# A change to a kernel

A Trainium2 kernel in Tile for eight cores. Each change is traced through the code before it is run; then its result is given, and at the end why.

## The inputs

From the reference program:

~~~python
D_MODEL = 1024
BATCH = 1
SEQ = 2048
DEPTH = 1
GRID_W = 64
N_HEADS = 8
N_KV_HEADS = 2
HEAD_DIM = 64
GQA_GROUP = N_HEADS // N_KV_HEADS
ATTN_WIDTH = N_HEADS * HEAD_DIM
KV_WIDTH = N_KV_HEADS * HEAD_DIM
LRU_WIDTH = D_MODEL - ATTN_WIDTH
LRU_BLOCKS = 8
LRU_BLOCK = LRU_WIDTH // LRU_BLOCKS
LRU_C = 8.0
LRU_CONV_W = 4
D_FF = 3 * D_MODEL
FFN_CONV_W = 3
Q_BLOCK = 128
ROPE_THETA = 10000.0
EPS = 1e-6
IN_WIDTH = ATTN_WIDTH + 2 * KV_WIDTH + 2 * LRU_WIDTH
kernel_name = "hymba_attn_rglru_convffn_encoder"
_drawn_inputs = setup_float32
def setup_float32(seed: int = 0) -> dict:
    key = jax.random.key(0)
    ks = jax.random.split(key, 32)
    f32 = jnp.float32
    def nrm(k, shape, scale):
        return jax.random.normal(k, shape, f32) * scale
    def gain(k, shape):
        return 1.0 + 0.02 * jax.random.normal(k, shape, f32)
    def lam_init(k):
        u = jax.random.uniform(k, (DEPTH, LRU_WIDTH), f32, 0.9, 0.999)
        a = u ** (1.0 / LRU_C)
        return jnp.log(a) - jnp.log1p(-a)
    L = DEPTH
    return {
        "x": jax.random.normal(ks[0], (BATCH, SEQ, D_MODEL), f32),
        "norm1_g": gain(ks[1], (L, D_MODEL)),
        "w_in": nrm(ks[2], (L, D_MODEL, IN_WIDTH), D_MODEL ** -0.5),
        "q_norm_g": gain(ks[3], (L, HEAD_DIM)),
        "k_norm_g": gain(ks[4], (L, HEAD_DIM)),
        "lru_conv_w": nrm(ks[5], (L, LRU_CONV_W, LRU_WIDTH), LRU_CONV_W ** -0.5),
        "lru_conv_b": nrm(ks[6], (L, LRU_WIDTH), 0.01),
        "wa_f": nrm(ks[7], (L, LRU_BLOCKS, LRU_BLOCK, LRU_BLOCK), LRU_BLOCK ** -0.5),
        "ba_f": nrm(ks[8], (L, LRU_BLOCKS, LRU_BLOCK), 0.01),
        "wx_f": nrm(ks[9], (L, LRU_BLOCKS, LRU_BLOCK, LRU_BLOCK), LRU_BLOCK ** -0.5),
        "bx_f": nrm(ks[10], (L, LRU_BLOCKS, LRU_BLOCK), 0.01),
        "lam_f": lam_init(ks[11]),
        "wa_b": nrm(ks[12], (L, LRU_BLOCKS, LRU_BLOCK, LRU_BLOCK), LRU_BLOCK ** -0.5),
        "ba_b": nrm(ks[13], (L, LRU_BLOCKS, LRU_BLOCK), 0.01),
        "wx_b": nrm(ks[14], (L, LRU_BLOCKS, LRU_BLOCK, LRU_BLOCK), LRU_BLOCK ** -0.5),
        "bx_b": nrm(ks[15], (L, LRU_BLOCKS, LRU_BLOCK), 0.01),
        "lam_b": lam_init(ks[16]),
        "w_out": nrm(ks[17], (L, D_MODEL, D_MODEL), D_MODEL ** -0.5),
        "norm2_g": gain(ks[18], (L, D_MODEL)),
        "w_up": nrm(ks[19], (L, D_MODEL, 2 * D_FF), D_MODEL ** -0.5),
        "up_conv_w": nrm(ks[20], (L, FFN_CONV_W, 2 * D_FF), FFN_CONV_W ** -0.5),
        "up_conv_b": nrm(ks[21], (L, 2 * D_FF), 0.01),
        "w_down": nrm(ks[22], (L, D_FF, D_MODEL), D_FF ** -0.5),
        "final_g": gain(ks[23], (D_MODEL,)),
    }
def setup_float32(seed=0):
    import zlib
    import numpy as np
    out = dict(_drawn_inputs(seed))
    spreads = {}
    factors = {'norm1_g': 4.126,
     'q_norm_g': 8.0,
     'k_norm_g': 8.0,
     'ba_f': 43.027,
     'bx_f': 40.27,
     'ba_b': 47.772,
     'bx_b': 43.629,
     'norm2_g': 11.763,
     'up_conv_b': 22.38,
     'final_g': 8.447}
    for name, (base, spread) in spreads.items():
        noise = np.random.default_rng([zlib.crc32(name.encode()), seed]).standard_normal(out[name].shape)
        drawn = base * np.exp(spread * noise) if base else spread * noise
        out[name] = __import__('jax').numpy.asarray(drawn.astype(out[name].dtype))
    for name, factor in factors.items():
        out[name] = (out[name] * factor).astype(out[name].dtype)
    return out
def setup_inputs():
    return {k: jnp.asarray(v).astype(jnp.bfloat16) for k, v in setup_float32(0).items()}
~~~

## The kernel

This version passes the check below. Parts that the changes do not touch are left out, as marked.

~~~python
import numpy as np
import concourse.bass as bass
import concourse.tile as tile
from concourse import mybir
from concourse.libnrt import PhysicalAddress, logical_to_physical_core_id
from concourse.masks import make_identity
from concourse.replica_groups import get_dma_mask_from_physical
F32, BF = mybir.dt.float32, mybir.dt.bfloat16
ACT = mybir.ActivationFunctionType
ALU = mybir.AluOpType
AX = mybir.AxisListType
EPS = 1e-6
GROUPS = [list(range(8))]
def input_shard_spec():
    eight = ("core_a", "core_b", "hbm")
    spec = {"lru_conv_w": (None, None, eight), "lru_conv_b": (None, eight)}
    for s in "fb":
        for n in ("wa_", "wx_"):
            spec[n + s] = (None, eight, None, None)
        for n in ("ba_", "bx_"):
            spec[n + s] = (None, eight, None)
        spec["lam_" + s] = (None, eight)
    return spec
def _rope_tables():
# ... lines 25 to 27 left out
    for half, pos in enumerate((t // 64, t % 64)):
        ang = pos.astype(np.float32)[:, None] * inv[None, :].astype(np.float32)
        o = half * 32
        cos[:, o:o + 16] = cos[:, o + 16:o + 32] = np.cos(ang)
        sin[:, o:o + 16], sin[:, o + 16:o + 32] = -np.sin(ang), np.sin(ang)
    return np.concatenate([cos, sin], axis=1)
# ... lines 34 to 45 left out
def _engine_masks(peers):
    for per in (4, 2, 1):
        free, got = 0xFFFF, {}
        for p in sorted(peers, key=lambda p: bin(p.mask).count("1")):
            m = 0
            for e in range(16):
                if (free & p.mask) >> e & 1 and bin(m).count("1") < per:
# ... lines 53 to 55 left out
        if all(bin(m).count("1") == per for m in got.values()):
            return got, per
    raise AssertionError("no engines")
def _exchange(tc, cc, sem, group_of, src_of, dst_of, acquire):
    for arm in tc.SwitchCoreId([mybir.EngineType.Pool], n=256):
        me = arm.logical % 8
        ranks = group_of(me)
        peers = [_Peer(arm, r) for r in ranks]
        masks, per = _engine_masks(peers)
        cc.remote_dma_fused([
            bass.RemoteDMATransfer(
                dma_engine_mask=masks[p.rank],
                pieces=[([src], [bass.Dst(dst, rid=p.rid, pnc=p.pnc, write_sem=sem.sem)])
                        for src, dst in zip(src_of(k), dst_of(ranks.index(me)))])
            for k, p in enumerate(peers)])
        cc.wait_inc(sem, per * len(ranks), acquire=acquire)
def _gather_to_0(tc, cc, sem, src, dst_of, acquire):
    for arm in tc.SwitchCoreId([mybir.EngineType.Pool], n=256):
        me = arm.logical % 8
        p = _Peer(arm, 0)
        cc.remote_dma_fused([bass.RemoteDMATransfer(
            dma_engine_mask=p.mask, srcs=[src],
            dsts=[bass.Dst(dst_of(me), rid=p.rid, pnc=p.pnc, write_sem=sem.sem)])])
        if me == 0:
# ... lines 80 to 84 left out
            cc.wait_inc(sem, n, acquire=acquire)
def kernel(tc, ins, outs):
# ... lines 87 to 92 left out
    x2d, w_in2, w_out2 = ins["x"][0], ins["w_in"][0], ins["w_out"][0]
    w_up2, w_down2 = ins["w_up"][0], ins["w_down"][0]
    from contextlib import ExitStack
    with ExitStack() as st:
        const = st.enter_context(tc.tile_pool(name="const", bufs=1))
        wts = st.enter_context(tc.tile_pool(name="wts", bufs=1))
# ... lines 99 to 101 left out
        exq = pst.enter_context(tc.tile_pool(name="exq", bufs=3, space=P))
        smp = pst.enter_context(tc.tile_pool(name="smp", bufs=1, space=P))
        smt = smp.tile([128, 4, 128], F32, name="smt")
        sm_next = [0]
        def mx():
            return mxp.tile([128, 1024], F32, name="mx")
        def ex(dt=F32):
            return exq.tile([128, 512 if dt == F32 else 1024], dt, name="ex")
        def sm(shape):
            i = sm_next[0] % 4
            sm_next[0] += 1
            return smt[0:shape[0], i, 0:shape[1]]
        w_out_sb = wts.tile([128, 8, 1024], BF, name="w_out_sb")
        xres = wts.tile([128, 2, 1024], BF, name="xres")
        xhrow = wts.tile([32, 128], BF, name="xhrow")
        fgb = wts.tile([128, 1024], BF, name="fgb")
        mixT = wts.tile([128, 2050], BF, name="mixT")
        rcv2 = [wts.tile([128, 8, 130], BF, name=f"rcv2_{h}") for h in range(2)]
        w_up_sb, w_dn = [], []
        def chunk(j):
            pool = st.enter_context(tc.tile_pool(name=f"chunk{j}", bufs=1, reuse_waits="tile"))
            w_up_sb.append(pool.tile([128, 2, 8, 768], BF, name=f"w_up{j}"))
            w_dn.append(pool.tile([128, 6, 1024], BF, name=f"w_dn{j}"))
        def load_chunk(j):
            for e in range(2):
                c0 = j * 768 + e * 3072
                nc.sync.dma_start(out=w_up_sb[j][:, e], in_=w_up2[:, c0:c0 + 768].rearrange("(k p) c -> p k c", p=128))
            nc.sync.dma_start(out=w_dn[j][:], in_=w_down2[j * 768:j * 768 + 768].rearrange("(i p) d -> p i d", p=128))
# ... lines 130 to 139 stand in the diff
        ptp = attx.enter_context(tc.tile_pool(name="ptp", bufs=24, side="right"))
        ph1 = ExitStack()
        p1 = ph1.enter_context(tc.tile_pool(name="p1", bufs=1, side="right"))
        x_sb = p1.tile([128, 4, 1024], BF, name="x_sb")
        wq_sb = p1.tile([128, 8, 384], BF, name="wq_sb")
        wl_sb = p1.tile([128, 8, 512], BF, name="wl_sb")
        r0 = pid % 4 * 512
        for a in range(4):
            nc.sync.dma_start(out=x_sb[:, a], in_=x2d[bass.ds(r0 + a * 128, 128), :])
# ... lines 149 to 154 stand in the diff
        g2 = p1.tile([128, 2, 64], BF, name="g2")
        grow = const.tile([8, 128], BF, name="grow")
        grow2 = const.tile([8, 128], BF, name="grow2")
        crow = const.tile([96, 2, 128], BF, name="crow")
        lpr = const.tile([128, 4], BF, name="lp")
        wd = const.tile([64, 4], BF, name="wd")
        mask = const.tile([128, 4], F32, name="mask")
        bda = const.tile([128, 128], BF, name="bda")
        bdx = const.tile([128, 128], BF, name="bdx")
        nc.vector.memset(bda[:], 0.0)
        nc.vector.memset(bdx[:], 0.0)
        nc.scalar.dma_start(out=grow[:], in_=ins["norm1_g"][0].rearrange("(k p) -> k p", p=128))
        nc.scalar.dma_start(out=g2[:, 0], in_=ins["q_norm_g"][0:1, :].partition_broadcast(128))
        nc.scalar.dma_start(out=g2[:, 1], in_=ins["k_norm_g"][0:1, :].partition_broadcast(128))
        nc.sync.dma_start(out=rope[:], in_=rope_c[bass.ds(r0, 512), :].rearrange("(a p) d -> p a d", p=128))
        load_in(wq_sb, 0, 256, pid // 4 * 256)
# ... lines 171 to 185 stand in the diff
        nc.vector.memset(eps_t[:], EPS)
        mhalf = const.tile([128, 2], F32, name="mhalf")
        nc.vector.memset(mhalf[:], -0.5)
        ones_f = const.tile([128, 128], F32, name="ones_f")
        nc.vector.memset(ones_f[:], 1.0)
        gT = const.tile([128, 16], F32, name="gT")
# ... lines 192 to 197 stand in the diff
        nc.vector.tensor_copy(wdf[:], wd[:])
        la = const.tile([128, 4], F32, name="la")
        nc.scalar.activation(la[:, 0:1], lpf[:, 2:3], ACT.Abs)
        nc.scalar.activation(la[:, 1:2], la[:, 0:1], ACT.Exp, scale=-1.0)
        nc.scalar.activation(la[:, 2:3], la[:, 1:2], ACT.Ln, bias=1.0)
        nc.vector.scalar_tensor_tensor(la[:, 3:4], lpf[:, 2:3], 0.0, la[:, 2:3], op0=ALU.min, op1=ALU.subtract)
        cl = const.tile([128, 4], F32, name="cl")
        nc.vector.tensor_scalar(cl[:, 0:1], la[:, 3:4], 4.0, None, op0=ALU.mult)
        nc.vector.tensor_scalar(cl[:, 1:2], la[:, 3:4], 8.0, None, op0=ALU.mult)
        nc.vector.tensor_scalar(cl[:, 2:4], lpf[:, 0:2], 0.5, None, op0=ALU.mult)
        lnh = const.tile([128, 1], F32, name="lnh")
        nc.vector.memset(lnh[:], float(np.log(0.5)))
        dg = const.tile([64, 4, 128], BF, name="dg")
        for j in range(4):
            for h in range(2):
                nc.vector.tensor_scalar(dg[:, j, h * 64:h * 64 + 64], ident[0:64, 0:64], wdf[:, j:j + 1], None, op0=ALU.mult)
        sel = const.tile([128, 2, 128], BF, name="sel")
# ... lines 215 to 311 stand in the diff
            nc.sync.dma_start(out=crow[(j % 2) * 48:(j % 2) * 48 + 48, j // 2], in_=src.rearrange("(k p) -> k p", p=128))
        gate(w_out_sb[0:1, 0, 0:1])
        gate(w_out_sb[64:65, 0, 0:1])
        for h in range(2):
            nc.sync.dma_start(out=w_out_sb[h * 64:h * 64 + 64], in_=w_out2[h * 512:h * 512 + 512].rearrange("(r p) d -> p r d", p=64))
        for h in range(2):
            gate(xres[0:1, h, 0:1])
            nc.sync.dma_start(out=xres[:, h], in_=x2d[bass.ds(pid * 128 + h * 1024, 128), :])
        for e in range(2):
            gate(w_up_sb[0][0:1, e, 0, 0:1])
        gate(w_dn[0][0:1, 0, 0:1])
        load_chunk(0)
        chunk(1)
        for e in range(2):
            gate(w_up_sb[1][0:1, e, 0, 0:1])
        gate(w_dn[1][0:1, 0, 0:1])
        load_chunk(1)
        for h in range(2):
            base = gpid * 128 + h * 1024
            for e, row in enumerate(((base + 2047) % 2048, (base + 128) % 2048)):
                nc.gpsimd.dma_start(out=xhrow[(h * 2 + e) * 8:(h * 2 + e) * 8 + 8], in_=x2d[bass.ds(row, 1), :].rearrange("o (k p) -> (o k) p", p=128))
        nc.gpsimd.dma_start(out=mask[:], in_=mask_c[bass.ds(gpid, 1), :].partition_broadcast(128))
        nc.gpsimd.dma_start(out=fgb[:], in_=ins["final_g"][None, :].partition_broadcast(128))
        ET = mybir.EngineType
        ms = ExitStack()
# ... lines 337 to 343 stand in the diff
        Aa = lpool.tile([128, 2048], F32, name="A")
        R = lpool.tile([128, 2048], F32, name="R")
        U = lpool.tile([128, 2048], F32, name="U")
        I_ = lpool.tile([128, 2048], BF, name="I_")
        H = lpool.tile([128, 2048], BF, name="H")
        Hb = H[:, ::-1]
        nc.gpsimd.memset(xrp[:, 0:2], 0.0)
        nc.gpsimd.memset(xrp[:, 2050:2052], 0.0)
        nc.gpsimd.tensor_copy(xrp[:, 2:2050].rearrange("p (r t) -> p r t", r=4), rcvl[0:64])
        def hs(hh):
# ... lines 354 to 378 stand in the diff
        def lru_mult(hh):
            nc.scalar.activation(R[:, hs(hh)], R[:, hs(hh)], ACT.Ln, scale=-1.0, bias=1.0)
            nc.scalar.activation(R[:, hs(hh)], R[:, hs(hh)], ACT.Exp, scale=0.5, bias=lnh[:])
            if hh == 0:
                nc.gpsimd.memset(R[:, 0:1], 0.5)
# ... lines 384 to 430 stand in the diff
                nc.tensor.matmul(po, pt[:, o + q * 128:o + q * 128 + 128], vaug[:, kt], start=(kt == 0), stop=(kt == 15))
            rc = ap2.tile([128, 1], F32, name="rc")
# ... lines 433 to 503 stand in the diff
        load_chunk(2)
        attx.close()
        pst.close()
        chunk(3)
        load_chunk(3)
        pdp = st.enter_context(tc.tile_pool(name="pdp", bufs=1, space=P, reuse_waits="tile"))
        pup = st.enter_context(tc.tile_pool(name="pup", bufs=4, space=P, reuse_waits="tile"))
        pmp = st.enter_context(tc.tile_pool(name="pmp", bufs=2, space=P, reuse_waits="tile"))
        def misc(shape, dt=F32):
            return pmp.tile(list(shape), dt, name="misc")
        pg2 = misc([128, 8], BF)
        nc.tensor.transpose(pg2[:], grow2[:], ident[0:8, 0:8])
        nc.vector.tensor_copy(gT[:, 8:16], pg2[:])
        cT = const.tile([128, 2, 96], F32, name="cT")
        for j in range(2):
            pc = misc([128, 96], BF)
            nc.tensor.transpose(pc[:], crow[:, j], ident[0:96, 0:96])
            nc.vector.tensor_copy(cT[:, j], pc[:])
        xhalo = const.tile([128, 2, 2, 8], BF, name="xhalo")
        pxh = misc([128, 32], BF)
        nc.tensor.transpose(pxh[:], xhrow[:], ident[0:32, 0:32])
        nc.vector.tensor_copy(xhalo[:].rearrange("p h e k -> p (h e k)"), pxh[:])
        ff = st.enter_context(tc.tile_pool(name="ff", bufs=1, side="right"))
        ff3 = st.enter_context(tc.tile_pool(name="ff3", bufs=4, side="right"))
        h2T = [ff.tile([128, 8, 130], BF, name=f"h2T{h}") for h in range(2)]
        x1 = [ff.tile([128, 1024], F32, name=f"x1{h}") for h in range(2)]
        fin = [ff.tile([128, 1024], BF, name=f"fin{h}") for h in range(2)]
        def inv_rms(src, junk, tag):
            ss = ff.tile([128, 1], F32, name=tag)
            nc.scalar.activation(junk, src, ACT.Square, accum_out=ss[:])
            nc.gpsimd.tensor_scalar(ss[:], ss[:], 1.0 / 1024, EPS, op0=ALU.mult, op1=ALU.add)
            nc.gpsimd.tensor_tensor(ss[:], ss[:], mhalf[:, 0:1], op=ALU.pow)
            return ss
        def project(h):
            rc = rcv2[h]
            for n in range(2):
                px = misc([128, 512])
                for r in range(8):
                    nc.tensor.matmul(px[:], rc[:, r, 1:129], w_out_sb[:, r, n * 512:n * 512 + 512], start=(r == 0), stop=(r == 7))
                nc.vector.tensor_tensor(x1[h][:, n * 512:n * 512 + 512], px[:], xres[:, h, n * 512:n * 512 + 512], op=ALU.add)
# ... lines 544 to 549 left out
            nc.vector.tensor_tensor(xh[:], pha[:].rearrange("p d e -> p e d"), xhalo[:, h], op=ALU.add)
            sqh = ff.tile([128, 16], F32, name=f"sqh{h}")
            nc.vector.tensor_tensor(sqh[:], xh[:].rearrange("p e d -> p (e d)"), xh[:].rearrange("p e d -> p (e d)"), op=ALU.mult)
# ... lines 553 to 555 left out
            nc.vector.tensor_reduce(rh[:], psh[:].rearrange("p (e d) -> p e d", e=2), axis=AX.X, op=ALU.add)
            nc.gpsimd.tensor_scalar(rh[:], rh[:], 1.0 / 1024, EPS, op0=ALU.mult, op1=ALU.add)
            nc.gpsimd.tensor_tensor(rh[:], rh[:], mhalf[:], op=ALU.pow)
            nc.vector.tensor_scalar(fin[h][:], x1[h][:], ss[:], None, op0=ALU.mult)
            pt = misc([128, 8, 128], BF)
            for k in range(8):
                nc.tensor.transpose(pt[:, k], fin[h][:, k * 128:k * 128 + 128], ident[:])
            nc.vector.tensor_tensor(h2T[h][:, :, 1:129], pt[:], gT[:, 8:16, None].to_broadcast([128, 8, 128]), op=ALU.mult)
            nc.vector.tensor_tensor(rh[:], rh[:], mask[:, h * 2:h * 2 + 2], op=ALU.mult)
            for e in range(2):
                nc.vector.scalar_tensor_tensor(h2T[h][:, :, e * 129], xh[:, e], rh[:, e:e + 1], gT[:, 8:16], op0=ALU.mult, op1=ALU.mult)
        def ffn(h, hooks):
            pd = pdp.tile([128, 1024], F32, name="pd")
            live = {}
            def up(i):
                pu = pup.tile([128, 2, 256], F32, name="pu")
                us = []
                for e in range(2):
                    for k in range(8):
                        nc.tensor.matmul(pu[:, e, 0:130], w_up_sb[i // 6][:, e, k, (i % 6) * 128:(i % 6) * 128 + 128], h2T[h][:, k], start=(k == 0), stop=(k == 7))
                    us.append(pu[:, e, 0:130])
                ys = []
                for e in range(2):
# ... lines 579 to 581 left out
                    nc.scalar.activation(y[:], u[:, 1:129], ACT.Identity, scale=cT[:, 0, 48 + f:49 + f], bias=cT[:, 1, 48 + f:49 + f])
                    ys.append(y)
                for e in range(2):
                    f = e * 24 + i
                    u, y = us[e], ys[e]
                    nc.vector.scalar_tensor_tensor(y[:], u[:, 0:128], cT[:, 0, f:f + 1], y[:], op0=ALU.mult, op1=ALU.add)
                    yb = ff3.tile([128, 128], BF, name=f"yb{e}")
                    nc.vector.scalar_tensor_tensor(yb[:], u[:, 2:130], cT[:, 1, f:f + 1], y[:], op0=ALU.mult, op1=ALU.add)
                    live[i, e] = yb
            def act(i):
                gg = ff3.tile([128, 128], BF, name="gg")
                nc.scalar.activation(gg[:], live[i, 0][:], ACT.Gelu_apprx_tanh)
                gm = ff3.tile([128, 128], BF, name="gm")
                nc.vector.tensor_tensor(gm[:], gg[:], live[i, 1][:], op=ALU.mult)
                live[i, "g"] = gm
            def down(i):
                for n in range(2):
                    nc.tensor.matmul(pd[:, n * 512:n * 512 + 512], live[i, "g"][:], w_dn[i // 6][:, i % 6, n * 512:n * 512 + 512], start=(i == 0), stop=(i == 23))
# ... lines 600 to 611 left out
            nc.vector.tensor_tensor(x2[:], pd[:], x1[h][:], op=ALU.add)
            ss = inv_rms(x2[:], fin[h][:], f"ssf{h}")
            nc.vector.scalar_tensor_tensor(fin[h][:], x2[:], ss[:], fgb[:], op0=ALU.mult, op1=ALU.mult)
        def gather(h, gat):
            with tc.collective(replica_groups=GROUPS, shared_outs=[gat], sems=1, stream=f"gather{h}") as cc:
                _gather_to_0(tc, cc, cc.sems[0], fin[h][:], lambda me: gat[:, me], [gat])
# ... lines 618 to 624 left out
~~~

## The check

Each version is built for the chip and then run in the instruction-level simulator with its race detector on. The run must end, and the outputs must be finite and agree with the reference within bounds. A version can fail by a data race, a semaphore race, a deadlock, NaN or inf, wrong values, a read of memory that it has not written, or a refusal by the build. The simulator fills memory that was never written with NaN and refuses most reads of bytes that still belong to an earlier tile. Tile gives a tile its slot at its first write; tiles of one tag take their slots in the order in which the code first writes them, while other ready work may be reordered; a deadlock over slots is found when the kernel is built.

## Change 1, to the kernel above

~~~diff
--- before.py
+++ after.py
@@ -130,10 +130,12 @@
         chunk(0)
         attx = ExitStack()
         att = attx.enter_context(tc.tile_pool(name="att", bufs=1, side="right"))
-        rcvq = att.tile([128, 4, 1280], BF, name="rcvq")
-        rcvl = att.tile([128, 4, 512], BF, name="rcvl")
         qaug = att.tile([65, 2048], BF, name="qaug")
         kaug = att.tile([65, 2048], BF, name="kaug")
+        qx = att.tile([128, 2048], BF, name="qx")
+        kx = att.tile([128, 2052], BF, name="kx")
+        rcvv = att.tile([128, 4, 256], BF, name="rcvv")
+        rcvl = att.tile([128, 4, 512], BF, name="rcvl")
         vaug = att.tile([128, 16, 65], BF, name="vaug")
         mcol = att.tile([128, 16], BF, name="mcol")
         ap2 = attx.enter_context(tc.tile_pool(name="ap2", bufs=2, side="right"))
@@ -149,6 +151,11 @@
         def load_in(dst, c0, n, src):
             nc.sync.dma_start(out=dst[:, :, c0:c0 + n], in_=w_in2[:, bass.ds(src, n)].rearrange("(k p) c -> p k c", p=128))
         nc.scalar.preload_act_table_set("natural_log_exp_and_others")
+        warm = const.tile([128, 512], BF, name="warm")
+        nc.vector.memset(warm[:], 0.0)
+        pw = ex()
+        for i in range(22):
+            nc.tensor.matmul(pw[:], warm[:, 0:128], warm[:], start=True, stop=True)
         ident = const.tile([128, 128], BF, name="ident")
         make_identity(nc, ident[:])
         rope = p1.tile([128, 4, 128], F32, name="rope")
@@ -171,15 +178,6 @@
         load_in(wq_sb, 256, 64, 512 + pid // 4 * 64)
         load_in(wq_sb, 320, 64, 640 + pid // 4 * 64)
         nc.sync.dma_start(out=grow2[:], in_=ins["norm2_g"][0].rearrange("(k p) -> k p", p=128))
-        for h, t in enumerate("fb"):
-            pr = slice(h * 64, h * 64 + 64)
-            nc.gpsimd.dma_start(out=lpr[pr, 2:3], in_=ins["lam_" + t][0:1, :].rearrange("o p -> p o"))
-            nc.gpsimd.dma_start(out=lpr[pr, 0:1], in_=ins["ba_" + t][0].rearrange("o p -> p o"))
-            nc.gpsimd.dma_start(out=lpr[pr, 1:2], in_=ins["bx_" + t][0].rearrange("o p -> p o"))
-            nc.gpsimd.dma_start(out=lpr[pr, 3:4], in_=ins["lru_conv_b"][0:1, :].rearrange("o p -> p o"))
-            nc.sync.dma_start(out=bda[pr, pr], in_=ins["wa_" + t][0, 0])
-            nc.sync.dma_start(out=bdx[pr, pr], in_=ins["wx_" + t][0, 0])
-        nc.sync.dma_start(out=wd[:], in_=ins["lru_conv_w"][0].rearrange("j p -> p j"))
         load_in(wl_sb, 0, 256, 768 + pid // 4 * 256)
         load_in(wl_sb, 256, 256, 1280 + pid // 4 * 256)
         eps_t = const.tile([128, 1], F32, name="eps_t")
@@ -192,6 +190,80 @@
         pg = sm([128, 8])
         nc.tensor.matmul(pg, grow[:], ident[0:8, 0:8], start=True, stop=True)
         nc.vector.tensor_copy(gT[:, 0:8], pg)
+        CSs = p1.tile([128, 4, 2, 2, 64], F32, name="CSs")
+        CS = p1.tile([128, 4, 2, 320], F32, name="CS")
+        g2s = p1.tile([128, 2, 64], BF, name="g2s")
+        nc.gpsimd.tensor_scalar(g2[:, 0], g2[:, 0], 0.125, None, op0=ALU.mult)
+        nc.gpsimd.tensor_copy(g2s[:].rearrange("p w (u v i) -> p (w u) v i", v=2, i=16),
+                              g2[:].rearrange("p w (u v i) -> p (w u) v i", v=2, i=16)[:, :, ::-1])
+        for w in range(2):
+            nc.gpsimd.tensor_tensor(CSs[:, :, 0, w], rope[:, :, 0:64], g2[:, w, None].to_broadcast([128, 4, 64]), op=ALU.mult)
+            nc.gpsimd.tensor_tensor(CSs[:, :, 1, w], rope[:, :, 64:128], g2s[:, w, None].to_broadcast([128, 4, 64]), op=ALU.mult)
+        for a in range(4):
+            for c in range(2):
+                nc.gpsimd.tensor_copy(CS[:, a, c, 0:256].rearrange("p (h d) -> p h d", d=64), CSs[:, a, c, 0, None].to_broadcast([128, 4, 64]))
+                nc.gpsimd.tensor_copy(CS[:, a, c, 256:320], CSs[:, a, c, 1])
+        for h, t in enumerate("fb"):
+            pr = slice(h * 64, h * 64 + 64)
+            nc.gpsimd.dma_start(out=lpr[pr, 2:3], in_=ins["lam_" + t][0:1, :].rearrange("o p -> p o"))
+            nc.gpsimd.dma_start(out=lpr[pr, 0:1], in_=ins["ba_" + t][0].rearrange("o p -> p o"))
+            nc.gpsimd.dma_start(out=lpr[pr, 1:2], in_=ins["bx_" + t][0].rearrange("o p -> p o"))
+            nc.gpsimd.dma_start(out=lpr[pr, 3:4], in_=ins["lru_conv_b"][0:1, :].rearrange("o p -> p o"))
+            nc.sync.dma_start(out=bda[pr, pr], in_=ins["wa_" + t][0, 0])
+            nc.sync.dma_start(out=bdx[pr, pr], in_=ins["wx_" + t][0, 0])
+        nc.sync.dma_start(out=wd[:], in_=ins["lru_conv_w"][0].rearrange("j p -> p j"))
+        ss1 = p1.tile([128, 4], F32, name="ss1")
+        rs1 = p1.tile([128, 4], F32, name="rs1")
+        h_sb = p1.tile([128, 4, 1024], BF, name="h_sb")
+        hT = p1.tile([128, 8, 512], BF, name="hT")
+        for a in range(4):
+            if a % 2:
+                nc.vector.scalar_tensor_tensor(h_sb[:, a], x_sb[:, a], 1.0, x_sb[:, a], op0=ALU.mult, op1=ALU.mult, accum_out=ss1[:, a:a + 1])
+            else:
+                nc.scalar.activation(h_sb[:, a], x_sb[:, a], ACT.Square, accum_out=ss1[:, a:a + 1])
+        for a in range(4):
+            nc.scalar.activation(rs1[:, a:a + 1], ss1[:, a:a + 1], ACT.Ln, scale=1.0 / 1024, bias=eps_t[:])
+            nc.scalar.activation(rs1[:, a:a + 1], rs1[:, a:a + 1], ACT.Exp, scale=-0.5)
+            nc.vector.tensor_scalar(h_sb[:, a], x_sb[:, a], rs1[:, a:a + 1], None, op0=ALU.mult)
+        for kp in range(4):
+            pT = ex(BF)
+            for e in range(2):
+                k = kp * 2 + e
+                for a in range(4):
+                    nc.tensor.transpose(pT[:, e * 512 + a * 128:e * 512 + a * 128 + 128], h_sb[:, a, k * 128:k * 128 + 128], ident[:])
+            nc.scalar.activation(hT[:, kp * 2], pT[:, 0:512], ACT.Copy, scale=gT[:, kp * 2:kp * 2 + 1])
+            nc.vector.tensor_scalar(hT[:, kp * 2 + 1], pT[:, 512:1024], gT[:, kp * 2 + 1:kp * 2 + 2], None, op0=ALU.mult)
+        sndq = p1.tile([64, 4, 512], BF, name="sndq")
+        sndk = p1.tile([64, 512], BF, name="sndk")
+        sndv = p1.tile([128, 256], BF, name="sndv")
+        sndl = p1.tile([128, 4, 512], BF, name="sndl")
+        t1 = p1.tile([128, 4, 320], F32, name="t1")
+        t2 = p1.tile([128, 4, 320], F32, name="t2")
+        sq = p1.tile([128, 4, 320], F32, name="sq")
+        ssh = p1.tile([128, 4, 5], F32, name="ssh")
+        qk = p1.tile([128, 4, 5, 64], BF, name="qk")
+        for ap in range(2):
+            pz = mx()
+            for a in (ap * 2, ap * 2 + 1):
+                z = pz[:, a % 2 * 512:a % 2 * 512 + 384]
+                for k in range(8):
+                    nc.tensor.matmul(z, hT[:, k, a * 128:a * 128 + 128], wq_sb[:, k], start=(k == 0), stop=(k == 7))
+                nc.scalar.activation(sq[:, a], z[:, 0:320], ACT.Square)
+                nc.scalar.copy(sndv[:, a * 64:a * 64 + 64], z[:, 320:384])
+                nc.vector.tensor_reduce(ssh[:, a], sq[:, a].rearrange("p (h d) -> p h d", d=64), axis=AX.X, op=ALU.add)
+                nc.scalar.activation(ssh[:, a], ssh[:, a], ACT.Ln, scale=1.0 / 64, bias=eps_t[:])
+                nc.scalar.activation(ssh[:, a], ssh[:, a], ACT.Exp, scale=-0.5)
+                nc.vector.tensor_tensor(t1[:, a], z[:, 0:320], CS[:, a, 0], op=ALU.mult)
+                nc.vector.tensor_tensor(t2[:, a].rearrange("p (h v i) -> p h v i", v=2, i=16),
+                                        z[:, 0:320].rearrange("p (h v i) -> p h v i", v=2, i=16)[:, :, ::-1],
+                                        CS[:, a, 1].rearrange("p (h v i) -> p h v i", v=2, i=16), op=ALU.mult)
+                nc.gpsimd.tensor_tensor(t1[:, a], t1[:, a], t2[:, a], op=ALU.add)
+                nc.vector.tensor_tensor(qk[:, a], t1[:, a].rearrange("p (h d) -> p h d", d=64),
+                                        ssh[:, a, :, None].to_broadcast([128, 5, 64]), op=ALU.mult)
+        nc.gpsimd.memset(mixT[:, 0:1], 0.0)
+        nc.gpsimd.memset(mixT[:, 2049:2050], 0.0)
+        nc.gpsimd.memset(kaug[64:65, :], 1.0)
+        nc.gpsimd.memset(vaug[:, :, 64:65], 1.0)
         lpf = const.tile([128, 4], F32, name="lpf")
         nc.vector.tensor_copy(lpf[:], lpr[:])
         wdf = const.tile([64, 4], F32, name="wdf")
@@ -215,97 +287,33 @@
         nc.vector.memset(sel[:], 0.0)
         nc.vector.tensor_copy(sel[0:64, 0, 64:128], ident[0:64, 0:64])
         nc.vector.tensor_copy(sel[64:128, 1, 64:128], ident[64:128, 64:128])
-        CSs = p1.tile([128, 4, 2, 2, 64], F32, name="CSs")
-        CS = p1.tile([128, 4, 2, 320], F32, name="CS")
-        for w in range(2):
-            sc = (0.125, 1.0)[w]
-            nc.vector.scalar_tensor_tensor(CSs[:, :, 0, w], rope[:, :, 0:64], sc, g2[:, w, None].to_broadcast([128, 4, 64]), op0=ALU.mult, op1=ALU.mult)
-            for a in range(4):
-                for e in range(2):
-                    nc.vector.scalar_tensor_tensor(
-                        CSs[:, a, 1, w].rearrange("p (u v i) -> p u v i", u=2, v=2)[:, :, e],
-                        rope[:, a, 64:128].rearrange("p (u v i) -> p u v i", u=2, v=2)[:, :, e], sc,
-                        g2[:, w].rearrange("p (u v i) -> p u v i", u=2, v=2)[:, :, 1 - e], op0=ALU.mult, op1=ALU.mult)
-        for a in range(4):
-            for c in range(2):
-                nc.gpsimd.tensor_copy(CS[:, a, c, 0:256].rearrange("p (h d) -> p h d", d=64), CSs[:, a, c, 0, None].to_broadcast([128, 4, 64]))
-                nc.gpsimd.tensor_copy(CS[:, a, c, 256:320], CSs[:, a, c, 1])
-        ss1 = p1.tile([128, 4], F32, name="ss1")
-        rs1 = p1.tile([128, 4], F32, name="rs1")
-        h_sb = p1.tile([128, 4, 1024], BF, name="h_sb")
-        hT = p1.tile([128, 8, 512], BF, name="hT")
-        for a in range(4):
-            if a % 2:
-                nc.vector.scalar_tensor_tensor(h_sb[:, a], x_sb[:, a], 1.0, x_sb[:, a], op0=ALU.mult, op1=ALU.mult, accum_out=ss1[:, a:a + 1])
-            else:
-                nc.scalar.activation(h_sb[:, a], x_sb[:, a], ACT.Square, accum_out=ss1[:, a:a + 1])
-        for a in range(4):
-            nc.scalar.activation(rs1[:, a:a + 1], ss1[:, a:a + 1], ACT.Ln, scale=1.0 / 1024, bias=eps_t[:])
-            nc.scalar.activation(rs1[:, a:a + 1], rs1[:, a:a + 1], ACT.Exp, scale=-0.5)
-            nc.vector.tensor_scalar(h_sb[:, a], x_sb[:, a], rs1[:, a:a + 1], None, op0=ALU.mult)
-        for kp in range(4):
-            pT = ex(BF)
-            for e in range(2):
-                k = kp * 2 + e
-                for a in range(4):
-                    nc.tensor.transpose(pT[:, e * 512 + a * 128:e * 512 + a * 128 + 128], h_sb[:, a, k * 128:k * 128 + 128], ident[:])
-            nc.scalar.activation(hT[:, kp * 2], pT[:, 0:512], ACT.Copy, scale=gT[:, kp * 2:kp * 2 + 1])
-            nc.vector.tensor_scalar(hT[:, kp * 2 + 1], pT[:, 512:1024], gT[:, kp * 2 + 1:kp * 2 + 2], None, op0=ALU.mult)
-        sndq = p1.tile([128, 4, 512], BF, name="sndq")
-        sndkv = p1.tile([128, 768], BF, name="sndkv")
-        sndl = p1.tile([128, 4, 512], BF, name="sndl")
-        t1 = p1.tile([128, 4, 320], F32, name="t1")
-        t2 = p1.tile([128, 4, 320], F32, name="t2")
-        sq = p1.tile([128, 4, 320], F32, name="sq")
-        ssh = p1.tile([128, 4, 5], F32, name="ssh")
-        qk = p1.tile([128, 4, 5, 2, 64], BF, name="qk")
-        for ap in range(2):
-            pz = mx()
-            for a in (ap * 2, ap * 2 + 1):
-                z = pz[:, a % 2 * 512:a % 2 * 512 + 384]
-                for k in range(8):
-                    nc.tensor.matmul(z, hT[:, k, a * 128:a * 128 + 128], wq_sb[:, k], start=(k == 0), stop=(k == 7))
-                nc.scalar.activation(sq[:, a], z[:, 0:320], ACT.Square)
-                nc.scalar.copy(sndkv[:, 512 + a * 64:576 + a * 64], z[:, 320:384])
-                nc.vector.tensor_tensor(t1[:, a], z[:, 0:320], CS[:, a, 0], op=ALU.mult)
-                nc.vector.tensor_tensor(t2[:, a].rearrange("p (h v i) -> p h v i", v=2, i=16),
-                                        z[:, 0:320].rearrange("p (h v i) -> p h v i", v=2, i=16)[:, :, ::-1],
-                                        CS[:, a, 1].rearrange("p (h v i) -> p h v i", v=2, i=16), op=ALU.mult)
-                nc.gpsimd.tensor_tensor(t1[:, a], t1[:, a], t2[:, a], op=ALU.add)
-            sl = slice(ap * 2, ap * 2 + 2)
-            nc.vector.tensor_reduce(ssh[:, sl].rearrange("p a h -> p (a h)"), sq[:, sl].rearrange("p a (h d) -> p (a h) d", d=64), axis=AX.X, op=ALU.add)
-            nc.scalar.activation(ssh[:, sl], ssh[:, sl], ACT.Ln, scale=1.0 / 64, bias=eps_t[:])
-            nc.scalar.activation(ssh[:, sl], ssh[:, sl], ACT.Exp, scale=-0.5)
-            for a in (ap * 2, ap * 2 + 1):
-                nc.vector.tensor_tensor(qk[:, a, :, 0], t1[:, a].rearrange("p (h d) -> p h d", d=64),
-                                        ssh[:, a, :, None].to_broadcast([128, 5, 64]), op=ALU.mult)
-                nc.gpsimd.tensor_copy(qk[:, a, :, 1], qk[:, a, :, 0])
-        nc.gpsimd.memset(mixT[:, 0:1], 0.0)
-        nc.gpsimd.memset(mixT[:, 2049:2050], 0.0)
-        nc.gpsimd.memset(kaug[64:65, :], 1.0)
-        nc.gpsimd.memset(vaug[:, :, 64:65], 1.0)
         def half(me):
             return [me // 4 * 4 + k for k in range(4)]
         def xryr(v):
+            px = mx()
             for j in range(2):
-                px = ex()
                 for k in range(8):
-                    nc.tensor.matmul(px[:], wl_sb[:, k, v * 256 + j * 128:v * 256 + j * 128 + 128], hT[:, k], start=(k == 0), stop=(k == 7))
+                    nc.tensor.matmul(px[:, j * 512:j * 512 + 512], wl_sb[:, k, v * 256 + j * 128:v * 256 + j * 128 + 128], hT[:, k], start=(k == 0), stop=(k == 7))
                 for o in range(2):
-                    nc.scalar.copy(sndl[v * 64:v * 64 + 64, j * 2 + o], px[o * 64:o * 64 + 64])
-        with tc.collective(replica_groups=GROUPS, shared_outs=[rcvl[:], rcvq[:]], sems=2, stream="in") as cc:
+                    nc.scalar.copy(sndl[v * 64:v * 64 + 64, j * 2 + o], px[o * 64:o * 64 + 64, j * 512:j * 512 + 512])
+        with tc.collective(replica_groups=GROUPS, shared_outs=[qaug[:], kx[:], rcvv[:], rcvl[:]], sems=2, stream="in") as cc:
+            xryr(0)
             for c in (4, 0, 1, 2, 3):
                 pq = ex(BF)
                 for a in range(4):
-                    nc.tensor.transpose(pq[:, a * 128:a * 128 + 128], qk[:, a, c].rearrange("p e d -> p (e d)"), ident[:])
-                nc.vector.tensor_copy(sndkv[:, 0:512] if c == 4 else sndq[:, c], pq[:, 0:512])
-            _exchange(tc, cc, cc.sems[0], half, lambda k: [sndq[:, k], sndkv[:]], lambda j: [rcvq[:, j, 0:512], rcvq[:, j, 512:1280]], [rcvq[:]])
-            xryr(0)
+                    nc.tensor.transpose(pq[0:64, a * 128:a * 128 + 128], qk[:, a, c], ident[:])
+                if c in (0, 2):
+                    nc.scalar.copy(sndq[:, c], pq[0:64, 0:512])
+                else:
+                    nc.vector.tensor_copy(sndk[:] if c == 4 else sndq[:, c], pq[0:64, 0:512])
+            _exchange(tc, cc, cc.sems[0], half, lambda k: [sndq[:, k], sndk[:], sndv[:]],
+                      lambda j: [qaug[0:64, j * 512:j * 512 + 512], kx[64:128, j * 512:j * 512 + 512], rcvv[:, j]],
+                      [qaug[0:64], kx[64:128, 0:2048], rcvv[:]])
             xryr(1)
             _exchange(tc, cc, cc.sems[1], half, lambda k: [sndl[:, k]], lambda j: [rcvl[:, j]], [rcvl[:]])
         ph1.close()
         def gate(dst):
-            nc.gpsimd.tensor_copy(dst, rcvq[0:1, 0, 0:1])
+            nc.gpsimd.tensor_copy(dst, rcvv[0:1, 0, 0:1])
         gate(crow[0:1, 0, 0:1])
         for j in range(4):
             src = ins["up_conv_w"][0, j] if j < 3 else ins["up_conv_b"][0]
@@ -337,7 +345,7 @@
         ms.enter_context(tc.manual_schedule(engines={ET.PE, ET.Activation, ET.DVE}))
         lr = ExitStack()
         lpool = lr.enter_context(tc.tile_pool(name="lru", bufs=1, side="right"))
-        xrp = lpool.tile([64, 2052], BF, name="xrp")
+        xrp = kx[0:64]
         gy = lpool.tile([128, 2048], BF, name="gy")
         xc = lpool.tile([128, 2048], BF, name="xc")
         xc_rev = xc[64:128, ::-1]
@@ -354,25 +362,23 @@
             return slice(hh * 1024, hh * 1024 + 1024)
         def lru_gelu():
             nc.scalar.activation(gy[64:128], rcvl[64:128].rearrange("p r t -> p (r t)"), ACT.Gelu_apprx_tanh)
-        def lru_conv(hh):
-            pc = mx()
-            for n in range(2):
-                t0 = hh * 1024 + n * 512
-                for j in range(4):
-                    nc.tensor.matmul(pc[:, n * 512:n * 512 + 512], dg[:, j], xrp[:, t0 + j:t0 + j + 512], start=(j == 0), stop=(j == 3))
-            nc.vector.tensor_scalar(xc[0:64, hs(hh)], pc[0:64], lpf[0:64, 3:4], None, op0=ALU.add)
-            nc.scalar.activation(xc_rev[:, hs(hh)], pc[64:128], ACT.Identity, bias=lpf[64:128, 3:4])
-        def lru_gate(hh):
+        def lru_conv(n):
+            pc = ex()
+            t0 = n * 512
+            for j in range(4):
+                nc.tensor.matmul(pc[:], dg[:, j], xrp[:, t0 + j:t0 + j + 512], start=(j == 0), stop=(j == 3))
+            nc.vector.tensor_scalar(xc[0:64, t0:t0 + 512], pc[0:64], lpf[0:64, 3:4], None, op0=ALU.add)
+            nc.scalar.activation(xc_rev[:, t0:t0 + 512], pc[64:128], ACT.Identity, bias=lpf[64:128, 3:4])
+        def lru_gate(n):
             for w, (dst, b) in enumerate(((R, 2), (I_, 3))):
-                pr = mx()
-                for n in range(2):
-                    t0 = hh * 1024 + n * 512
-                    nc.tensor.matmul(pr[:, n * 512:n * 512 + 512], (bda, bdx)[w][:], xc[:, t0:t0 + 512], start=True, stop=True)
-                nc.scalar.activation(dst[:, hs(hh)], pr[:], ACT.Tanh, scale=0.5, bias=cl[:, b:b + 1])
+                pr = ex()
+                t0 = n * 512
+                nc.tensor.matmul(pr[:], (bda, bdx)[w][:], xc[:, t0:t0 + 512], start=True, stop=True)
+                nc.scalar.activation(dst[:, t0:t0 + 512], pr[:], ACT.Tanh, scale=0.5, bias=cl[:, b:b + 1])
         def lru_a(hh):
             nc.scalar.activation(R[:, hs(hh)], R[:, hs(hh)], ACT.Exp, scale=cl[:, 1:2], bias=cl[:, 1:2])
-            nc.vector.tensor_scalar(R[:, hs(hh)], R[:, hs(hh)], 1.0 - 2.0 ** -23, None, op0=ALU.min)
-            nc.vector.tensor_scalar(I_[:, hs(hh)], I_[:, hs(hh)], 1.0, None, op0=ALU.add)
+            nc.gpsimd.tensor_scalar(R[:, hs(hh)], R[:, hs(hh)], 1.0 - 2.0 ** -23, None, op0=ALU.min)
+            nc.gpsimd.tensor_scalar(I_[:, hs(hh)], I_[:, hs(hh)], 1.0, None, op0=ALU.add)
             nc.gpsimd.tensor_tensor(U[:, hs(hh)], I_[:, hs(hh)], xc[:, hs(hh)], op=ALU.mult)
         def lru_a0(hh):
             nc.scalar.activation(Aa[:, hs(hh)], R[:, hs(hh)], ACT.Exp, scale=cl[:, 0:1], bias=cl[:, 0:1])
@@ -384,47 +390,45 @@
             nc.gpsimd.tensor_tensor(U[:, hs(hh)], U[:, hs(hh)], R[:, hs(hh)], op=ALU.mult)
         def lru_scan(hh):
             nc.vector.tensor_tensor_scan(H[:, hs(hh)], Aa[:, hs(hh)], U[:, hs(hh)], H[:, 1023:1024] if hh else 0.0, op0=ALU.mult, op1=ALU.add)
-        def lru_out(hh):
-            ph = mx()
+        def lru_out(n):
+            ph = ex()
+            t0 = n * 512
+            nc.tensor.matmul(ph[:], sel[:, 0], H[:, t0:t0 + 512], start=True, stop=False)
+            nc.tensor.matmul(ph[:], sel[:, 1], Hb[:, t0:t0 + 512], start=False, stop=True)
+            nc.vector.tensor_tensor(mixT[64:128, 1 + t0:513 + t0], ph[64:128], gy[64:128, t0:t0 + 512], op=ALU.mult)
+        nc.gpsimd.tensor_copy(vaug[:, :, 0:64].rearrange("p (r a) d -> p r a d", a=4), rcvv[:].rearrange("p r (a d) -> p r a d", a=4))
+        blocks = [(0, 2), (2, 4), (6, 3), (9, 4), (13, 3)]
+        PTs, live = {}, {}
+        def max_half(i):
+            qt, hh = divmod(i, 2)
+            if hh == 0:
+                live["m2"] = ap2.tile([128, 2], F32, name="m2")
+            ps = mx()
             for n in range(2):
-                t0 = hh * 1024 + n * 512
-                nc.tensor.matmul(ph[:, n * 512:n * 512 + 512], sel[:, 0], H[:, t0:t0 + 512], start=True, stop=False)
-                nc.tensor.matmul(ph[:, n * 512:n * 512 + 512], sel[:, 1], Hb[:, t0:t0 + 512], start=False, stop=True)
-            nc.vector.tensor_tensor(mixT[64:128, 1 + hh * 1024:1025 + hh * 1024], ph[64:128], gy[64:128, hs(hh)], op=ALU.mult)
-        nc.gpsimd.tensor_copy(vaug[:, :, 0:64].rearrange("p (r a) d -> p r a d", a=4), rcvq[:, :, 1024:1280].rearrange("p r (a d) -> p r a d", a=4))
-        def augment():
-            nc.vector.tensor_copy(qaug[0:64].rearrange("p (r t) -> p r t", r=4), rcvq[0:64, :, 0:512])
-            nc.vector.tensor_copy(kaug[0:64].rearrange("p (r t) -> p r t", r=4), rcvq[0:64, :, 512:1024])
-        def max_tile(qt):
-            m2 = ap2.tile([128, 2], F32, name="m2")
-            for hh in range(2):
-                ps = mx()
-                for n in range(2):
-                    rp = slice(n * 64, n * 64 + 64)
-                    nc.tensor.matmul(ps[:, n * 512:n * 512 + 512], rcvq[rp, qt // 4, qt % 4 * 128:qt % 4 * 128 + 128],
-                                     rcvq[rp, hh * 2 + n, 512:1024], start=True, stop=True)
-                nc.vector.tensor_reduce(m2[:, hh:hh + 1], ps[:], axis=AX.X, op=ALU.max)
-            nc.vector.tensor_reduce(mcol[:, qt:qt + 1], m2[:], axis=AX.X, op=ALU.max, negate=True)
+                q, k = ((qaug, kaug), (qx, kx))[n]
+                rp = slice(n * 64, n * 64 + 64)
+                c0 = (hh * 2 + n) * 512
+                nc.tensor.matmul(ps[:, n * 512:n * 512 + 512], q[rp, qt * 128:qt * 128 + 128], k[rp, c0:c0 + 512], start=True, stop=True)
+            nc.vector.tensor_reduce(live["m2"][:, hh:hh + 1], ps[:], axis=AX.X, op=ALU.max)
+            if hh:
+                nc.vector.tensor_reduce(mcol[:, qt:qt + 1], live["m2"][:], axis=AX.X, op=ALU.max, negate=True)
         def max_row(qt):
             pm = sm([1, 128])
             nc.tensor.matmul(pm, mcol[:, qt:qt + 1], ident[:], start=True, stop=True)
             nc.vector.tensor_copy(qaug[64:65, qt * 128:qt * 128 + 128], pm)
-        PTs = {}
-        def exp_part(b, lo, hi):
+        def exp_unit(b, j):
             q0, nq = blocks[b]
             w = nq * 128
             per = 512 // w
-            for k0 in range(lo, hi, per):
-                ps = ex()
-                for i in range(per):
-                    kt = k0 + i
-                    nc.tensor.matmul(ps[:, i * w:i * w + w], kaug[:, kt * 128:kt * 128 + 128], qaug[:, q0 * 128:q0 * 128 + w], start=True, stop=True)
-                pt = ptp.tile([128, 512], BF, name="PT")
-                nc.scalar.activation(pt[:, 0:per * w], ps[:, 0:per * w], ACT.Exp)
-                for i in range(per):
-                    PTs[b, k0 + i] = (pt, i * w)
-        def av_tile(b, q):
-            q0, nq = blocks[b]
+            ps = ex()
+            for i in range(per):
+                kt = j * per + i
+                nc.tensor.matmul(ps[:, i * w:i * w + w], kaug[:, kt * 128:kt * 128 + 128], qaug[:, q0 * 128:q0 * 128 + w], start=True, stop=True)
+            pt = ptp.tile([128, 512], BF, name="PT")
+            nc.scalar.activation(pt[:, 0:per * w], ps[:, 0:per * w], ACT.Exp)
+            for i in range(per):
+                PTs[b, j * per + i] = (pt, i * w)
+        def av_mm(b, q):
             po = sm([128, 65])
             for kt in range(16):
                 pt, o = PTs[b, kt]
@@ -433,71 +437,73 @@
             nc.vector.reciprocal(rc[:], po[:, 64:65])
             ao = ap2.tile([128, 64], BF, name="ao")
             nc.vector.tensor_scalar(ao[:], po[:, 0:64], rc[:], None, op0=ALU.mult)
-            return ao
-        def av_out(b, q, ao):
+            live[b, q] = ao
+        def av_out(b, q):
             pt = sm([64, 128])
-            nc.tensor.matmul(pt, ao[:], ident[:], start=True, stop=True)
+            nc.tensor.matmul(pt, live[b, q][:], ident[:], start=True, stop=True)
             t0 = 1 + (blocks[b][0] + q) * 128
             nc.scalar.copy(mixT[0:64, t0:t0 + 128], pt)
-        def av(b, qs):
-            for q in qs:
-                av_out(b, q, av_tile(b, q))
-        blocks = [(0, 2), (2, 4), (6, 3), (9, 4), (13, 3)]
         def mix_exchange(h, cc):
             _exchange(tc, cc, cc.sems[h], lambda me: list(range(8)),
                       lambda r: [mixT[:, h * 1024 + r * 128:h * 1024 + r * 128 + 130]], lambda j: [rcv2[h][:, j]], [rcv2[h][:]])
-        def M(*qts):
-            for qt in qts:
-                max_tile(qt)
-                if qt:
-                    max_row(qt - 1)
-        M(0, 1, 2)
-        augment()
-        exp_part(0, 0, 8)
-        M(3)
-        exp_part(0, 8, 16)
-        M(4)
-        lru_gelu()
-        lru_conv(0)
-        lru_conv(1)
-        M(5)
-        lru_gate(0)
-        M(6)
-        lru_gate(1)
-        nc.scalar.preload_act_table_set("natural_log_exp_and_others")
-        lru_a0(0)
-        lru_a(0)
-        lru_a0(1)
-        lru_a(1)
-        exp_part(1, 0, 4)
-        M(7)
-        av(0, (0, 1))
-        lru_mult(0)
-        lru_mult(1)
-        exp_part(1, 4, 10)
-        M(8)
-        exp_part(1, 10, 16)
-        M(9)
-        lru_scan(0)
-        exp_part(2, 0, 8)
-        lru_scan(1)
-        av(1, (0, 1, 2, 3))
-        exp_part(2, 8, 16)
-        lru_out(0)
-        lru_out(1)
-        M(10)
-        av(2, (0, 1, 2))
+        def E(b, lo, hi):
+            n = 16 // (512 // (blocks[b][1] * 128))
+            return [(lambda j=j: exp_unit(b, j), b if j == n - 1 else None) for j in range(lo, min(hi, n))]
+        def L(f, *a):
+            return [(lambda: f(*a), None)]
+        work, avq, lag = [], [], []
+        def run_lag():
+            todo, lag[:] = lag[:], []
+            for f in todo:
+                f()
+        def half_slot(h, n_units):
+            if h < 32:
+                max_half(h)
+            run_lag()
+            if h < 32 and h % 2:
+                lag.append(lambda: max_row(h // 2))
+            if avq:
+                bq = avq.pop(0)
+                av_mm(*bq)
+                lag.append(lambda: av_out(*bq))
+            for _ in range(n_units):
+                if work:
+                    f, b = work.pop(0)
+                    f()
+                    if b is not None:
+                        avq.extend((b, q) for q in range(blocks[b][1]))
+        nc.vector.tensor_copy(kaug[0:64], kx[64:128, 0:2048])
+        nc.vector.tensor_copy(qx[64:128], qaug[0:64])
+        for h in range(5):
+            half_slot(h, 0)
+        for n in range(4):
+            work += E(0, 2 * n, 2 * n + 2) + L(lru_conv, n)
+        for h in range(5, 9):
+            half_slot(h, 3)
+        work += L(lru_gelu)
+        for n in range(4):
+            work += L(lru_gate, n)
+        work += L(nc.scalar.preload_act_table_set, "natural_log_exp_and_others")
+        for hh in range(2):
+            work += L(lambda hh=hh: (lru_a0(hh), lru_a(hh)))
+        for h in range(9, 17):
+            half_slot(h, 1)
+        work += E(1, 0, 4) + L(lru_mult, 0) + E(1, 4, 6) + L(lru_mult, 1) + E(1, 6, 10) + L(lru_scan, 0) + E(1, 10, 14)
+        work += L(lru_scan, 1) + E(1, 14, 16) + E(2, 0, 8)
+        for n in range(4):
+            work += L(lru_out, n) + E(2, 8 + 2 * n, 10 + 2 * n)
+        h = 17
+        while work or avq:
+            half_slot(h, 2)
+            h += 1
+        run_lag()
         with tc.collective(replica_groups=GROUPS, shared_outs=[r[:] for r in rcv2], sems=2) as cc:
             mix_exchange(0, cc)
-            M(11, 12, 13)
-            exp_part(3, 0, 8)
-            M(14)
-            exp_part(3, 8, 16)
-            M(15)
-            max_row(15)
-            av(3, (0, 1, 2, 3))
-            exp_part(4, 0, 16)
-            av(4, (0, 1, 2))
+            work += E(3, 0, 16) + E(4, 0, 16)
+            while work or avq or h < 32:
+                half_slot(h, 2)
+                h += 1
+            run_lag()
             mix_exchange(1, cc)
         lr.close()
         chunk(2)
~~~

### Trace

1. Hunks in order.
 - `att` pool: `rcvq` is dropped. `qx` [128,2048], `kx` [128,2052] and `rcvv` [128,4,256] are added, and `qaug` becomes a remote destination.
 - A `warm` tile in `const` and 22 matmuls into `pw`, a tile of tag "ex".
 - The gate-parameter DMAs, `CS`/`CSs`, norm, `hT`, projection and rope blocks move up. `g2` is scaled in place, `g2s` is new, `qk` loses its duplicate axis, and `sndkv` becomes `sndk` plus `sndv`.
 - `xryr` uses `mx()`. `xryr(0)` goes first inside the collective, and three pieces are sent per peer.
 - `gate` reads `rcvv`, and `xrp` becomes `kx[0:64]`.
 - `lru_conv`, `lru_gate` and `lru_out` run per 512 columns in `ex()`. Two ops of `lru_a` go to GpSimd.
 - Attention is driven by `half_slot`, with the queues `work`, `avq` and `lag`.

2. Space while `p1` is open, bytes per partition with 32-byte padding.
 - Left side: printed `const` 6080, `wts` 31072, chunk 0 36864, together 74016.
 - Right side: `att` 24672, `ap2` 384, `ptp` 24576. `p1` is 83616, made of inputs and rope 24832, `CSs`+`CS` 14336, `g2s` and statistics 320, `h_sb`+`hT` 16384, sends 9728, `t1`/`t2`/`sq` 15360, `ssh`+`qk` 2656.
 - The sum is 207264 against about 212992. This pool was larger before: `qk` shrinks by 2560.
 - LRU phase: 110880 + 49632 + 40960 = 201472, which fits.

3. Space at the FFN: does the permanent 1024 bytes of `warm` overflow it?
 - Left with four chunks: 6080 + 31072 + 147456 = 184608, so 28384 remain.
 - Printed `ff`/`ff3` tiles take about 21000: `h2T` 4160, `x1` 8192, `fin` 4096, `yb0`/`yb1`/`gg`/`gm` 4096, and small ones.
 - About 7.3 KiB stay for `y` and `x2`, whose shapes are left out. One fp32 `x2` with bf16 `y` fits. The total cannot be formed, so this stays a residual risk.

4. Is `pw` legal?
 - `nc.vector.memset(warm[:], 0.0)` writes the operand before the first matmul. The output is 512 fp32, one bank. Each matmul has `start=True`, so nothing accumulates.
 - The slot frees after the last matmul, since no reader exists. Three "ex" slots serve later `ex(BF)` tiles.

5. Does the rope scaling match?
 - The old table multiplied sine block e by gain block 1-e, with 0.125 for w=0 only. The new code scales `g2[:, 0]` by 0.125, exact in bf16, before `g2s` is copied with v reversed.
 - For w=0, u=0, v=0, `g2s` holds 0.125*g2[16:32], as required. `CSs[:, :, 1, w]` has shape [128,4,64], like both inputs.
 - GpSimd reads only SBUF here and each partition stays on its own core, so the cross-core hazard of consecutive Pool instructions does not arise.

6. Moved blocks: is any name read before its write?
 - `hT` needs `ident`, `gT` and `eps_t`, all written above. `lpf`, `wdf` and `dg` still follow the moved `lpr` and `wd` loads. The `bda` and `bdx` memsets precede their DMAs.
 - `ssh[:, a]` is reduced per a before Ln and Exp, and `qk[:, a]` is its later consumer. All agree.

7. The exchange.
 - Transposes put [64,128] into `pq[0:64, ...]`; head c goes to `sndq[:, c]`, and c=4 to `sndk`.
 - Pieces for sender j: `sndq[:, k]` [64,512] to `qaug[0:64, j*512..]`, `sndk` to `kx[64:128, j*512..]`, `sndv` [128,256] to `rcvv[:, j]`. For j=3 the columns end at 2048, inside both tiles.
 - Does a third piece change the count? `wait_inc(sem, per * len(ranks))` counts engines per transfer, and a transfer already carried two pieces.
 - `acquire` names the three regions that arrive. Row 64 of `qaug` and `kx[0:64]` receive nothing remotely. Nothing printed shows a demand that acquired regions equal the shared outputs.

8. Aliasing in `kx`.
 - `xrp` writes columns 0:2, 2:2050 and 2050:2052 of partitions 0:64, so every column that conv reads is written: the last trip n=3, j=3 reads 1539:2051.
 - K occupies partitions 64:128, columns 0:2048. The bytes are disjoint, and 64:128, 2048:2052 is never read.

9. `max_half`.
 - For n=0 the operands are `qaug[0:64]` and `kaug[0:64]`; for n=1 `qx[64:128]` and `kx[64:128]`. Start partitions agree within each pair.
 - c0 takes 0, 512, 1024 and 1536. The two row tiles write different banks of `ps`, which avoids the row-tile collision that the Trainium skill's PSUM page describes.
 - Both DVE copies, into `kaug[0:64]` and `qx[64:128]`, precede h=0.

10. Is `qaug` row 64 written before each exponent block?
 - `lag.append(lambda: max_row(h // 2))` captures the parameter h of that call, so each closure holds its own value. `bq` is local likewise.
 - Row 1 is queued at h=3 and written at h=4; block 0 starts at h=5. E(0) has 8 units and conv 4, giving 12 over h=5..8 at three each.
 - The next 8 items take h=9..16. Block 1 starts at h=17 and needs row 5, written at h=12.
 - The third list has 40 items, h=17..36. Block 2 starts at item 21, h=27, and needs row 8, written at h=18.
 - Row 15 is written at h=32, before blocks 3 and 4 from h=40.

11. PT slots, 24.
 - Block 0 uses 8, freed by `av_mm` at h=9 and 10.
 - Block 1 uses 16 and ends at item 20, h=26; its four `av_mm` run at h=27..30.
 - Block 2 adds two per slot: 16+6=22 after h=29. At h=30 `av_mm` precedes the new units.
 - Blocks 3 and 4 repeat this, h=40..55, again 22. No unit waits on a later `av_mm`, so there is no slot cycle.

12. Shared bank `smt`.
 - `po` accumulates 16 matmuls in one uninterrupted loop; `max_row` and `av_out` come before or after it, never inside. No second `start` clears an open group. Readers are ordered by the bank dependency.

13. LRU order.
 - All convs precede all gates, necessary because `xc_rev` fills from the far end. `lru_a0` reads R before `lru_a` overwrites it.
 - Both scans precede `lru_out`, which reads `Hb`. `R` and `I_` are SBUF, legal on GpSimd.

14. The mix exchanges.
 - Exchange 0 reads columns up to 1026, tokens up to 1024, tile 8. Block 2 covers tiles 6..8; its `av_mm` run at h=37..39 and the trailing `run_lag()` issues the last `av_out`.
 - Exchange 1 follows block 4 and another `run_lag()`.

15. Weighing. No printed line leads to a fault. The riskiest new access is the exponent matmul on `qaug[:, ...]` with its row 64, closed by `run_lag()` one slot after each append (step 10). What remains is the unseen FFN tile total of step 3, and after it the partial acquire regions. The forecast is a pass.

Verdict before the run: it passes the check (chance of passing: 79 in 100).

### Result

The version passed the check.

## Why change 1 passed

A near version read memory that it had not written, or went out of bounds:

~~~text
concourse.bass_interp.WorkerFailure: Worker process crashed during simulation: 1 (exit code 1), 2 (exit code 1), 4 (exit code 1), 5 (exit code 1), 6 (exit code 1), 7 (exit code 1), 8 (exit code 1)
Worker 1 raised RuntimeError: Attempt to read data for sbuf tensor lp_189 (id: 33) accessed memory that's uninitialized
(The other workers' errors are in this exception's `raised`, and on stderr.)
~~~

From that version to this one:

~~~diff
--- before.py
+++ after.py
@@ -191,27 +191,4 @@
         nc.tensor.matmul(pg, grow[:], ident[0:8, 0:8], start=True, stop=True)
         nc.vector.tensor_copy(gT[:, 0:8], pg)
-        lpf = const.tile([128, 4], F32, name="lpf")
-        nc.vector.tensor_copy(lpf[:], lpr[:])
-        wdf = const.tile([64, 4], F32, name="wdf")
-        nc.vector.tensor_copy(wdf[:], wd[:])
-        la = const.tile([128, 4], F32, name="la")
-        nc.scalar.activation(la[:, 0:1], lpf[:, 2:3], ACT.Abs)
-        nc.scalar.activation(la[:, 1:2], la[:, 0:1], ACT.Exp, scale=-1.0)
-        nc.scalar.activation(la[:, 2:3], la[:, 1:2], ACT.Ln, bias=1.0)
-        nc.vector.scalar_tensor_tensor(la[:, 3:4], lpf[:, 2:3], 0.0, la[:, 2:3], op0=ALU.min, op1=ALU.subtract)
-        cl = const.tile([128, 4], F32, name="cl")
-        nc.vector.tensor_scalar(cl[:, 0:1], la[:, 3:4], 4.0, None, op0=ALU.mult)
-        nc.vector.tensor_scalar(cl[:, 1:2], la[:, 3:4], 8.0, None, op0=ALU.mult)
-        nc.vector.tensor_scalar(cl[:, 2:4], lpf[:, 0:2], 0.5, None, op0=ALU.mult)
-        lnh = const.tile([128, 1], F32, name="lnh")
-        nc.vector.memset(lnh[:], float(np.log(0.5)))
-        dg = const.tile([64, 4, 128], BF, name="dg")
-        for j in range(4):
-            for h in range(2):
-                nc.vector.tensor_scalar(dg[:, j, h * 64:h * 64 + 64], ident[0:64, 0:64], wdf[:, j:j + 1], None, op0=ALU.mult)
-        sel = const.tile([128, 2, 128], BF, name="sel")
-        nc.vector.memset(sel[:], 0.0)
-        nc.vector.tensor_copy(sel[0:64, 0, 64:128], ident[0:64, 0:64])
-        nc.vector.tensor_copy(sel[64:128, 1, 64:128], ident[64:128, 64:128])
         CSs = p1.tile([128, 4, 2, 2, 64], F32, name="CSs")
         CS = p1.tile([128, 4, 2, 320], F32, name="CS")
@@ -288,4 +265,27 @@
         nc.gpsimd.memset(kaug[64:65, :], 1.0)
         nc.gpsimd.memset(vaug[:, :, 64:65], 1.0)
+        lpf = const.tile([128, 4], F32, name="lpf")
+        nc.vector.tensor_copy(lpf[:], lpr[:])
+        wdf = const.tile([64, 4], F32, name="wdf")
+        nc.vector.tensor_copy(wdf[:], wd[:])
+        la = const.tile([128, 4], F32, name="la")
+        nc.scalar.activation(la[:, 0:1], lpf[:, 2:3], ACT.Abs)
+        nc.scalar.activation(la[:, 1:2], la[:, 0:1], ACT.Exp, scale=-1.0)
+        nc.scalar.activation(la[:, 2:3], la[:, 1:2], ACT.Ln, bias=1.0)
+        nc.vector.scalar_tensor_tensor(la[:, 3:4], lpf[:, 2:3], 0.0, la[:, 2:3], op0=ALU.min, op1=ALU.subtract)
+        cl = const.tile([128, 4], F32, name="cl")
+        nc.vector.tensor_scalar(cl[:, 0:1], la[:, 3:4], 4.0, None, op0=ALU.mult)
+        nc.vector.tensor_scalar(cl[:, 1:2], la[:, 3:4], 8.0, None, op0=ALU.mult)
+        nc.vector.tensor_scalar(cl[:, 2:4], lpf[:, 0:2], 0.5, None, op0=ALU.mult)
+        lnh = const.tile([128, 1], F32, name="lnh")
+        nc.vector.memset(lnh[:], float(np.log(0.5)))
+        dg = const.tile([64, 4, 128], BF, name="dg")
+        for j in range(4):
+            for h in range(2):
+                nc.vector.tensor_scalar(dg[:, j, h * 64:h * 64 + 64], ident[0:64, 0:64], wdf[:, j:j + 1], None, op0=ALU.mult)
+        sel = const.tile([128, 2, 128], BF, name="sel")
+        nc.vector.memset(sel[:], 0.0)
+        nc.vector.tensor_copy(sel[0:64, 0, 64:128], ident[0:64, 0:64])
+        nc.vector.tensor_copy(sel[64:128, 1, 64:128], ident[64:128, 64:128])
         def half(me):
             return [me // 4 * 4 + k for k in range(4)]
~~~

The rule, from the code's order and the near version's message: Tile links a read to writes traced before it, so a tile's loads must stand above its first reader.

This change moves the parameter DMAs, `nc.gpsimd.dma_start(out=lpr[pr, 2:3], ...)` and its neighbours, from above `eps_t` to below the `CS` block. The near version had them there already but left `nc.vector.tensor_copy(lpf[:], lpr[:])` just after `nc.vector.tensor_copy(gT[:, 0:8], pg)`, ahead of the loads. Its message names `lp_189`, and `lpr` is the tile named "lp": "accessed memory that's uninitialized". The message prints no instruction, but that `lpf` copy is the only line among those moved by the repair that reads `lpr`.

The two hunks only move the block from `lpf` to `sel` below `nc.gpsimd.memset(vaug[:, :, 64:65], 1.0)`, after the loads. Every `lpr` column is then written first, for both halves: 2, 0, 1 and 3. `wdf` had the same inversion with `wd`, though no message reached it. In the kernel before the change, the loads stood above `eps_t`, so `lpf` followed them.

Later users, `dg` and `lpf` in `lru_conv` and `cl` in `lru_gate`, still come after the block. The chip was not run.

The trace in hindsight. The forecast was right. Step 6 decided it: "`lpf`, `wdf` and `dg` still follow the moved `lpr` and `wd` loads" is the order the near version broke, though step 15 ranked `qaug` row 64 as the riskiest access. One item of step 1 is false: it lists the gate-parameter DMAs among the blocks that move up, but the diff moves them down, from above `eps_t` to below the `CS` block, and that downward move is what makes the order of their readers matter. The recount agrees: 207264 and 201472 bytes, 12, 8 and 40 work items, block 2 starting at h=27, a peak of 22 PT slots, and blocks 3 and 4 over h=40..55. Step 3 rested on the left-out shapes of `y` and `x2`, and step 7 on an unseen builder rule about acquire regions. The pass settles both for the build and the simulator.

To carry over. When loads are moved down past a block in Tile code, list every reader of the loaded tiles and check that each is still written below the loads, small casts such as `lpf` and `wdf` included.
